# A change to a kernel

A Trainium2 kernel in raw Bass. Each change is traced through the code before it is run; then its result is given, and at the end why.

## The inputs

From the reference program:

~~~python
D_MODEL = 1024
BATCH = 1
SEQ = 512
DEPTH = 2
DEC_BATCH = 1
DEC_SEQ = 64
PAST_LEN = 512
CHUNK = 64
PLE_DIM = 256
HEAD_DIM = 64
NORM_EPS = 1e-6
NEG_BIG = -1e30
TINY = 1e-30
Q_BLOCK = 128
D_FF = 2816
MLA_HEADS = 6
MLA_Q_LORA = 256
MLA_KV_LORA = 128
MLA_NOPE = 64
MLA_ROPE = 32
MLA_V = 64
ROPE_BASE = 10000.0
SWA_HEADS = 6
SWA_KV_HEADS = 2
SWA_WINDOW = 128
SWA_WIN_CHUNKS = SWA_WINDOW // CHUNK
HG_HEADS = 4
HG_KEY = 64
HG_VAL = 64
MLA_IN = MLA_Q_LORA + MLA_KV_LORA + MLA_ROPE
SWA_IN = (SWA_HEADS + 2 * SWA_KV_HEADS) * HEAD_DIM
HG_IN = HG_HEADS * (2 * HG_KEY + 2 * HG_VAL)
D_IN = MLA_IN + SWA_IN + HG_IN
D_MIX = MLA_HEADS * MLA_V + SWA_HEADS * HEAD_DIM + HG_HEADS * HG_VAL
kernel_name = 'hybrid_mla_swa_hgrn2_streaming_step'
_drawn_inputs = setup_inputs
def setup_inputs(seed: int = 0) -> dict:
    key = jax.random.key(seed)
    ks = jax.random.split(key, 40)
    it = iter([ks[j] for j in range(40)])
    nrm = lambda shape, scale: jax.random.normal(next(it), shape, jnp.float32) * scale
    gain = lambda shape: 1.0 + 0.05 * jax.random.normal(next(it), shape, jnp.float32)
    return {
        'x_prompt': nrm((BATCH, SEQ, D_MODEL), 1.0),
        'x_sample': nrm((DEC_BATCH, DEC_SEQ, D_MODEL), 1.0),
        'p_prompt': nrm((DEPTH, BATCH, SEQ, PLE_DIM), 1.0),
        'p_sample': nrm((DEPTH, DEC_BATCH, DEC_SEQ, PLE_DIM), 1.0),
        'cache_mla_ckv': nrm((DEPTH, DEC_BATCH, PAST_LEN, MLA_KV_LORA), 1.0),
        'cache_mla_krope': nrm((DEPTH, DEC_BATCH, PAST_LEN, MLA_ROPE), 1.0),
        'cache_swa_k': nrm((DEPTH, DEC_BATCH, SWA_WINDOW, SWA_KV_HEADS, HEAD_DIM), 1.0),
        'cache_swa_v': nrm((DEPTH, DEC_BATCH, SWA_WINDOW, SWA_KV_HEADS, HEAD_DIM), 1.0),
        'state_hgrn': nrm((DEPTH, DEC_BATCH, HG_HEADS, HG_KEY, HG_VAL), 0.5),
        'ffn1_norm': gain((DEPTH, D_MODEL)),
        'ffn1_up': nrm((DEPTH, D_MODEL, 2 * D_FF), D_MODEL ** -0.5),
        'ffn1_down': nrm((DEPTH, D_FF, D_MODEL), D_FF ** -0.5),
        'mix_norm': gain((DEPTH, D_MODEL)),
        'w_in': nrm((DEPTH, D_MODEL, D_IN), D_MODEL ** -0.5),
        'mla_q_norm': gain((DEPTH, MLA_Q_LORA)),
        'mla_w_uq': nrm((DEPTH, MLA_Q_LORA, MLA_HEADS * (MLA_NOPE + MLA_ROPE)), MLA_Q_LORA ** -0.5),
        'mla_kv_norm': gain((DEPTH, MLA_KV_LORA)),
        'mla_w_ukv': nrm((DEPTH, MLA_KV_LORA, MLA_HEADS * (MLA_NOPE + MLA_V)), MLA_KV_LORA ** -0.5),
        'swa_sinks': nrm((DEPTH, SWA_HEADS), 0.5),
        'hg_lb_logits': nrm((DEPTH, HG_HEADS * HG_KEY), 0.5),
        'hg_out_norm': gain((DEPTH, HG_VAL)),
        'w_out': nrm((DEPTH, D_MIX, D_MODEL), D_MIX ** -0.5),
        'ffn2_norm': gain((DEPTH, D_MODEL)),
        'ffn2_up': nrm((DEPTH, D_MODEL, 2 * D_FF), D_MODEL ** -0.5),
        'ffn2_down': nrm((DEPTH, D_FF, D_MODEL), D_FF ** -0.5),
        'ple_norm': gain((DEPTH, D_MODEL)),
        'ple_gate': nrm((DEPTH, D_MODEL, D_MODEL), D_MODEL ** -0.5),
        'ple_proj': nrm((DEPTH, PLE_DIM, D_MODEL), PLE_DIM ** -0.5),
        'final_norm': gain((D_MODEL,)),
    }
def setup_inputs(seed=0):
    import zlib
    import numpy as np
    out = dict(_drawn_inputs(seed))
    spreads = {}
    factors = {'mla_q_norm': 8.0, 'swa_sinks': 8.0, 'hg_out_norm': 3.408, 'ple_norm': 4.861}
    for name, (base, spread) in spreads.items():
        noise = np.random.default_rng([zlib.crc32(name.encode()), seed]).standard_normal(out[name].shape)
        drawn = base * np.exp(spread * noise) if base else spread * noise
        out[name] = __import__('jax').numpy.asarray(drawn.astype(out[name].dtype))
    for name, factor in factors.items():
        out[name] = (out[name] * factor).astype(out[name].dtype)
    return out
~~~

## The kernel

This version passes the check below. Parts that the changes do not touch are left out, as marked.

~~~python
from contextlib import ExitStack
import numpy as np
import concourse.bass as bass
from concourse import mybir
F32 = mybir.dt.float32
F32R = mybir.dt.float32r
U8 = mybir.dt.uint8
ALU = mybir.AluOpType
ACT = mybir.ActivationFunctionType
AX = mybir.AxisListType
P = 128
DEPTH, D_MODEL, D_FF = 2, 1024, 2816
PROMPT, SAMPLE, PAST = 512, 64, 512
TOK = PROMPT + SAMPLE
HALF = TOK // 2
KD = D_MODEL // P
EPS, TINY = 1e-6, 1e-30
CHUNK_W = KD * P
FF_GROUPS = (8, 8, 6)
ROPE, NOPE = 32, 64
MLA_SCALE = (NOPE + ROPE) ** -0.5
SWA_SCALE = 64 ** -0.5
NEG = -1e30
FAR = 1e33
W_SLOTS, RAW_SLOTS, AHEAD = 4, 2, 3
LEVELS = 7
HG_CHUNK = 64
N_HG = TOK // HG_CHUNK
S_SAMPLE = N_HG
BLOCKS = ((0, 128), (128, 128), (256, 128), (384, 128), (512, 64))
W_IN = ("f0", "f1", "q0", "q1", "i0", "i1", "ckv", "kr", "cq0", "cq1", "swk", "swv", "g0", "g1",
        "swq0", "swq1", "swq2", "spare")
BESIDE = {"ckv": ("V0", "V1"), "kr": ("K0", "K1"), "cq0": ("D0", "D1"), "cq1": ("L0", "L1"), "swk": ("L2", "L3"),
          "swv": ("L4", "L5"), "g0": ("L6", "L7"), "g1": ("H0", "L8"), "swq0": ("L9", "L10"),
          "swq1": ("L11", "L12"), "swq2": ("L13", "H1")}
STEPS = [x for beside in BESIDE.values() for x in beside]
TAIL = list(BESIDE)
def levels_beside(at):
    if not 0 <= at < len(TAIL):
        return ()
    return tuple(int(x[1:]) for x in BESIDE[TAIL[at]] if x[0] == "L")
PAR = dict(mix=0, ffn2=8, ple=16, next=24, q_norm=32, kv_norm=34, hg_out=35, sink=36)
PAR_W = 42
def plan():
    chunks, uses, last_use = {}, {}, []
    def use(name):
        uses[name] = len(uses)
    def chunk(name, *made):
        chunks[name] = len(chunks)
        for m in made or (name,):
            use(m)
        last_use.append(len(uses) - 1)
    def ffn(f):
        for g, pairs in enumerate(FF_GROUPS):
            for q in range(2 * pairs):
                chunk(f"{f}.{g}.up{q}")
                if g == 0 and q == 1:
                    use(f"{f}.norm")
            for m in range(KD):
                chunk(f"{f}.{g}.down{m}")
# ... lines 61 to 87 left out
CH, US, LAST = plan()
N_CH = len(CH)
PAD_US = -len(US) % 4
N_US = len(US) + PAD_US
PAIRS, VARIANTS = 6, 5
MEAN_SQUARES, HEAD_NORM, HEAD_HI = 8, (15, 16, 18, 19), 21
UNITS = PAIRS * VARIANTS
PIECES = ("R", "K", "N", "E", "C", "V")
def unit(u):
    pair, v = divmod(u, VARIANTS)
    return ("swa" if pair < 3 else "mla"), pair % 3, v
def unit_keys(u):
    kind, _, v = unit(u)
    if kind == "swa":
        return (128, 256, 256, 256, 192)[v]
    return (128, 256, 384, 512, PAST + SAMPLE)[v]
def unit_tiles(u):
    kind, _, v = unit(u)
    if kind == "swa":
        return ((0,), (0, 1), (1, 2), (2, 3), (4, 5))[v]
    return ((0,), (0, 1), (0, 1, 2), (0, 1, 2, 3), (4, 5, 6, 7, 8))[v]
def opens_mla_pair(u):
    return u < UNITS and u % VARIANTS == 0 and unit(u)[0] == "mla"
def score_uses():
    uses = {}
    for u in range(UNITS):
        if u == MEAN_SQUARES + 3:
            for j in range(2):
                uses["M", j] = len(uses)
        if opens_mla_pair(u):
            for piece in PIECES:
                uses[piece, unit(u)[1]] = len(uses)
        uses["s", u] = len(uses)
    return uses
X = score_uses()
S_USES = len(X) // 2
assert len(X) % 2 == 0
def out_tile(pair):
    return (pair + 3) % 6
class Event:
    def __init__(self, ctx, nc, name, per, seed=0):
        self.sem = ctx.enter_context(nc.semaphore(name))
        self.per, self.seed = per, seed
    def at(self, layer, count, more=0):
        return layer * self.per + (count + self.seed) + more
def hybrid_step(nc, x_t, p_t, w_all, uq, ukv, par_d, logits_d, cos_sin, ident_d, ones_d, head_ones_d, comb_d,
# ... lines 134 to 136 left out
    with ctx:
        base = -(-nc.sbuf_base // 64) * 64
        top = [base]
        def place(name, shape, dt=F32, at=None):
            size = int(np.prod(shape[1:])) * (1 if dt == U8 else 4)
            offset = top[0] if at is None else at
            if at is None:
                top[0] += -(-size // 32) * 32
            return nc.alloc_sbuf_tensor_at(name, shape, dt, offset=offset)
        T_BYTES = TOK * 4
# ... lines 147 to 152 left out
        hid_hi = place("hid_hi", [P, KD, TOK], F32R)
        hid_lo_at = top[0]
        hid_lo = place("hid_lo", [P, KD, TOK], F32R)
        w_raw = place("w_raw", [P, RAW_SLOTS, CHUNK_W])
        w_hi = place("w_hi", [P, W_SLOTS, CHUNK_W], F32R)
        w_lo = place("w_lo", [P, W_SLOTS, CHUNK_W], F32R)
# ... lines 159 to 179 left out
        G = place("G", [P, 2, TOK])
# ... lines 181 to 189 left out
        V = place("V", [P, 2, N_HG, 64])
        S = place("S", [P, 2, N_HG + 2, 64])
# ... lines 192 to 205 left out
        A = place("A", [P, 2, N_HG, 64], at=hid_at + 3 * T_BYTES)
# ... lines 207 to 220 left out
        def over(name, shape):
            t = place(name, shape, at=off[0])
            off[0] += -(-int(np.prod(shape[1:])) * 4 // 32) * 32
            assert off[0] <= xg_end
            return t
# ... lines 226 to 232 left out
        ps = ctx.enter_context(nc.psum_tensor("ps", [P, 8, 512], F32))
        def slot(u):
            return ps[:, bank(u):bank(u) + 2, 0:HALF]
        def bank(u):
            return 2 * (u % (2 if beside_hgrn(u) else 4))
        def beside_hgrn(u):
            return US["ckv"] <= u <= US["swq2"]
        def hg_bank(name):
            return 4 + 2 * (STEPS.index(name) % 2)
        def hg_flat(name):
            b0 = hg_bank(name)
            return ps[:, b0:b0 + 2, :].rearrange("p a n -> p (a n)")
        def hg_chunks(b0, first, count):
            at = 64 * (first - 4 if first >= 4 else first)
            bank_no = b0 + (1 if first >= 4 else 0)
            return ps[:, bank_no, at:at + 64 * count]
        def blocks64(ap):
            return ap.rearrange("p (c t) -> p c t", t=HG_CHUNK)
        def halves(ap):
            return ap.rearrange("p (a n) -> p a n", a=2)
        def ev(name, per, seed=0):
            return Event(ctx, nc, name, per, seed)
# ... lines 255 to 257 left out
        made = ev("made", N_US, 8)
# ... lines 259 to 282 left out
        f_ln = ev("f_ln", 1)
        G_ready = ev("G_ready", 2 * N_HG)
        eG_ready = ev("eG_ready", 1)
        qG_ready = ev("qG_ready", 2)
        kd_diff = ev("kd_diff", 1)
        kd_exp = ev("kd_exp", 1)
        kd_ready = ev("kd_ready", 1)
        V_turned = ev("V_turned", 2)
        V_ready = ev("V_ready", 2)
        kd_turned = ev("kd_turned", 2)
        kdT_ready = ev("kdT_ready", 2)
        half_made = ev("half_made", 18)
        dS_made = ev("dS_made", 2)
        S_ready = ev("S_ready", 2 * N_HG)
        lv_diff = ev("lv_diff", 24)
        lv_exp = ev("lv_exp", 12)
        lv_qk = ev("lv_qk", 24)
        A_made = ev("A_made", 14)
        A_taken = ev("A_taken", 14)
        O_made = ev("O_made", 2)
        O_out = ev("O_out", 4)
        O_sq = ev("O_sq", 1)
        O_norm = ev("O_norm", 4)
        O_hi = ev("O_hi", 1)
        O_lo = ev("O_lo", 1)
        k_placed = ev("k_placed", 2)
        s_made = [ev(f"s_made{i}", S_USES) for i in range(2)]
        s_free = [ev(f"s_free{i}", 2 * S_USES, 2) for i in range(2)]
        scored = ev("scored", UNITS)
        bound_done = ev("bound_done", UNITS)
        exp_done = ev("exp_done", UNITS // 2)
        recip_done = ev("recip_done", UNITS)
        id_ready = ev("id_ready", UNITS)
        turned = ev("turned", UNITS)
        probT_ready = ev("probT_ready", UNITS)
        pv_done = ev("pv_done", UNITS)
        att_hi = ev("att_hi", PAIRS)
        att_lo = ev("att_lo", PAIRS)
        sample_half = ev("sample_half", 3)
        p_split = ev("p_split", 1)
        p_ready = ev("p_ready", 1)
        sig_done = ev("sig_done", 8)
        emb_mul = ev("emb_mul", 8)
        h_emb = ev("h_emb", 8)
        y_done = ev("y_done", 0)
        stored = ev("stored", 16 * 10)
        out_flat = ps[:, 4:6, :].rearrange("p a n -> p (a n)")[:, 0:TOK]
        block = ctx.enter_context(nc.Block())
        def exp_wait(engine, layer, u):
            if unit(u)[0] == "swa":
                engine.wait_ge(exp_done.sem, exp_done.at(layer, u + 1))
            else:
                slot_wait(engine, layer, X["s", u])
        def slot_wait(engine, layer, x):
            engine.wait_ge(s_free[x % 2].sem, s_free[x % 2].at(layer, 2 * (x // 2 + 1)))
        def made_wait(engine, layer, x):
            engine.wait_ge(s_made[x % 2].sem, s_made[x % 2].at(layer, x // 2 + 1))
        def s_pair(x):
            return ps[:, 2 * (x % 2):2 * (x % 2) + 2, :]
        def s_flat(x):
            return s_pair(x).rearrange("p a n -> p (a n)")
        def by_itself(engine):
            engine.sem_inc(passed.sem, 1)
        UP = [(f, g, pairs) for f in ("ffn1", "ffn2") for g, pairs in enumerate(FF_GROUPS)]
        def hid_before(f, g):
            return sum(FF_GROUPS[:g]) + (22 if f == "ffn2" else 0)
        @block.sync
        def _(sp):
            def load(layer, n, count):
                assert n % RAW_SLOTS == 0 and count % RAW_SLOTS == 0
                with sp.Fori(0, count // RAW_SLOTS) as i:
                    for s in range(RAW_SLOTS):
                        sp.wait_ge(wlo_ready.sem, layer * N_CH + (n + s + 1) + i * RAW_SLOTS)
                        sp.dma_start(w_raw[:, s, :], w_all[layer * N_CH + (n + s) + i * RAW_SLOTS]) \
                          .then_inc(raw_in[s].sem, 16)
            with sp.Fori(0, DEPTH) as L:
                load(L, 0, 16)
                sp.wait_ge(xg_ready.sem, xg_ready.at(L, 0))
                sp.dma_start(par[:, :], par_d[L]).then_inc(layer_in.sem, 16)
# ... lines 362 to 368 left out
                load(L, 16, n_mix - 16)
                sp.wait_ge(made.sem, made.at(L, US["swq2"] + 1))
                for a in range(2):
                    sp.dma_start(kT[64:96, a, PROMPT:PROMPT + PAST], krope_c[L]).then_inc(late_in.sem, 16)
# ... lines 373 to 400 left out
        def _(act):
# ... lines 402 to 407 left out
            def split_hi(layer, n, more=0):
                s = n % W_SLOTS
                act.wait_ge(raw_in[n % RAW_SLOTS].sem,
                            layer * raw_in[0].per + 16 * (n // RAW_SLOTS + 1) + more * (16 * 4 // RAW_SLOTS))
                free = LAST[n - 4] + 1 if n >= 4 else LAST[N_CH + n - 4] + 1 - len(US) - PAD_US
                act.wait_ge(made.sem, layer * N_US + (free + made.seed) + more * 4)
                act.activation(w_hi[:, s, :], w_raw[:, n % RAW_SLOTS, :], ACT.Copy).then_inc(whi_ready.sem, 1)
            def step(layer, n, more=0):
                split_hi(layer, n + AHEAD, more) if n + AHEAD < N_CH else split_hi(layer + 1, n + AHEAD - N_CH, more)
            def root(layer, use, scale, out, k):
                act.wait_ge(made.sem, made.at(layer, US[use] + 1))
                act.activation(halves(out), slot(US[use]), ACT.Sqrt, bias=eps[:, 0:1], scale=scale) \
                   .then_inc(root_done.sem, 1)
            def xg_split(t, gain):
                act.activation(xg_hi[:, t, :], h[:, t, :], ACT.Copy, scale=par[:, gain + t:gain + t + 1]) \
                   .then_inc(xhi_ready.sem, 1)
# ... lines 424 to 430 left out
            def ffn(L, f):
                for g, pairs in enumerate(FF_GROUPS):
                    c0, u0 = CH[f"{f}.{g}.up0"], US[f"{f}.{g}.up0"]
                    j0 = hid_before(f, g)
                    def two_pairs(i, c, u, tile, first):
                        for pr in range(2):
                            step(L, c + 2 * pr, i)
                            if first and pr == 0:
                                step(L, c + 1, i)
                                root(L, f"{f}.norm", 1.0, r[:, :], 0)
                            ug = u + 2 * pr + (1 if first and pr else 0)
                            act.wait_ge(drained.sem, drained.at(L, ug + 1, i * 4))
                            act.activation(gate[:, pr, :], gate[:, pr, :], ACT.Silu).then_inc(silu_done.sem, 1)
                            if not (first and pr == 0):
                                step(L, c + 2 * pr + 1, i)
                            act.wait_ge(prod_done.sem, prod_done.at(L, j0 + tile + pr + 1, i * 2))
                            act.activation(hid_hi[:, tile + pr + i * 2, :], val[:, pr, :], ACT.Copy) \
                               .then_inc(hidhi_ready.sem, 1)
                    if g == 0:
                        two_pairs(0, c0, u0, 0, True)
                        with act.Fori(0, pairs // 2 - 1) as i:
                            two_pairs(i, c0 + 4, u0 + 5, 2, False)
                    else:
                        with act.Fori(0, pairs // 2) as i:
                            two_pairs(i, c0, u0, 0, False)
                    d0, v0 = CH[f"{f}.{g}.down0"], US[f"{f}.{g}.down0"]
                    if g < len(FF_GROUPS) - 1:
                        with act.Fori(0, KD // 4) as i:
                            for q in range(4):
                                step(L, d0 + q, i)
                        continue
                    for m in range(KD):
                        step(L, d0 + m)
                        act.wait_ge(drained.sem, drained.at(L, v0 + m + 1))
                        if f == "ffn1" and m == 0:
                            act.wait_ge(layer_in.sem, layer_in.at(L, layer_in.per))
                        xg_split(m, PAR["mix"] if f == "ffn1" else PAR["ple"])
# ... lines 468 to 508 left out
            def to_head_rows(dst, j, name):
                src = hg_flat(name)
                for a in range(2):
                    rows = slice(64 * a, 64 * a + 64)
                    for half in range(2):
                        act.activation(dst[rows, j, half:8:2, :],
                                       src[64 * half:64 * half + 64, 0:512]
                                       .rearrange("p (b k) -> p b k", b=4)[:, :, 64 * a:64 * a + 64], ACT.Copy)
                    ins = act.activation(dst[rows, j, 8, :], src[0:64, 512 + 64 * a:512 + 64 * a + 64], ACT.Copy)
                return ins
            def exponent(L, n):
                j, lv = divmod(n, LEVELS)
                if lv:
                    act.wait_ge(lv_diff.sem, lv_diff.at(L, 2 * (n - j)))
                    act.activation(lv_e[:, n % 2, :], lv_e[:, n % 2, :], ACT.Exp).then_inc(lv_exp.sem, 1)
            def head_out(L, j):
                act.wait_ge(O_made.sem, O_made.at(L, j + 1))
                for first, count in ((0, 4), (4, 5)):
                    ins = act.activation(hk[:, j, 64 * first:64 * (first + count)],
                                         hg_chunks(hg_bank(f"H{j}"), first, count), ACT.Copy, scale=0.125)
                ins.then_inc(O_out.sem, 2)
# ... lines 530 to 570 left out
            def copy_t(L, u):
                v, n = unit(u)[2], len(unit_tiles(u))
                act.wait_ge(turned.sem, turned.at(L, u + 1))
                if u >= 2:
                    act.wait_ge(pv_done.sem, pv_done.at(L, u - 1))
                if v == 4:
                    act.activation(probT[0:64, u % 2, 1, 0:P], ps[0:64, 7, 0:P], ACT.Copy)
                    act.activation(probT[:, u % 2, 0, 0:P * (n - 1)], ps[:, 6, 0:P * (n - 1)], ACT.Copy) \
                       .then_inc(probT_ready.sem, 1)
                else:
                    act.activation(probT[:, u % 2, :, 0:P * n], ps[:, 6:8, 0:P * n], ACT.Copy) \
                       .then_inc(probT_ready.sem, 1)
            def outputs(L, pair):
                act.wait_ge(pv_done.sem, pv_done.at(L, VARIANTS * (pair + 1)))
                if pair == 3:
                    act.wait_ge(O_norm.sem, O_norm.at(L, 3))
                act.activation(hid_hi[:, out_tile(pair), :], out_flat, ACT.Copy).then_inc(att_hi.sem, 1)
            def attention(L):
                softmax_exp(L, 0)
# ... lines 590 to 592 left out
                for u in range(UNITS):
# ... lines 594 to 607 left out
                    if u == HEAD_HI:
                        act.wait_ge(O_norm.sem, O_norm.at(L, 4))
                        act.activation(hid_hi[:, 6:8, :], hk[:, :, :], ACT.Copy).then_inc(O_hi.sem, 1)
                outputs(L, PAIRS - 1)
            with act.Fori(0, DEPTH) as L:
# ... lines 613 to 630 left out
                for t in range(KD):
                    act.wait_ge(h_emb.sem, h_emb.at(L, t + 1))
                    xg_split(t, PAR["next"])
            act.wait_ge(made.sem, DEPTH * N_US + made.seed + 1)
            act.activation(halves(r[:, :]), slot(0), ACT.Sqrt, bias=eps[:, 0:1]).then_inc(root_done.sem, 1)
        @block.vector
        def _(dve):
# ... lines 638 to 640 left out
            def split_lo(layer, n, more=0):
                s = n % W_SLOTS
                dve.wait_ge(whi_ready.sem, whi_ready.at(layer, n + 1, more * 4))
                dve.tensor_tensor(w_lo[:, s, :], w_raw[:, n % RAW_SLOTS, :], w_hi[:, s, :].bitcast(F32),
                                  ALU.subtract).then_inc(wlo_ready.sem, 1)
            def step(layer, n, more=0):
                split_lo(layer, n + AHEAD, more) if n + AHEAD < N_CH else split_lo(layer + 1, n + AHEAD - N_CH, more)
            def inverse(layer, use, roots, out, early=None):
                dve.wait_ge(root_done.sem, root_done.at(layer, roots))
                if early is None:
                    dve.reciprocal(out, out).then_inc(drained.sem, 1)
                    dve.wait_ge(drained.sem, drained.at(layer, US[use] + 1))
                else:
                    dve.reciprocal(out, out).then_inc(inverted.sem, 1)
                    dve.wait_ge(inverted.sem, inverted.at(layer, early))
            def scaled(layer, u, out, more=0):
                dve.wait_ge(made.sem, made.at(layer, u + 1, more * 4))
                return dve.tensor_tensor(out, slot(u), halves(r[:, :]), ALU.mult)
            def xg_rest(layer, t, count, gain):
                dve.wait_ge(xhi_ready.sem, count)
                dve.scalar_tensor_tensor(xg_lo[:, t, :], h[:, t, :], par[:, gain + t:gain + t + 1],
                                         xg_hi[:, t, :].bitcast(F32), ALU.mult, ALU.subtract) \
                   .then_inc(xg_ready.sem, 1)
# ... lines 664 to 686 left out
            def ffn(L, f):
                roots = 1 if f == "ffn1" else 5
                for g, pairs in enumerate(FF_GROUPS):
                    c0, u0 = CH[f"{f}.{g}.up0"], US[f"{f}.{g}.up0"]
                    j0 = hid_before(f, g)
                    def two_pairs(i, c, u, tile, first):
                        for pr in range(2):
                            step(L, c + 2 * pr, i)
                            if first and pr == 0:
                                step(L, c + 1, i)
                                inverse(L, f"{f}.norm", roots, r[:, :], 1 if f == "ffn1" else 3)
                            ug = u + 2 * pr + (1 if first and pr else 0)
                            scaled(L, ug, halves(gate[:, pr, :]), i).then_inc(drained.sem, 1)
                            if not (first and pr == 0):
                                step(L, c + 2 * pr + 1, i)
                            scaled(L, ug + 1, halves(val[:, pr, :]), i) \
                                .then_inc(drained.sem, 2 if first and pr == 0 else 1)
                            j = j0 + tile + pr
                            dve.wait_ge(drained.sem, drained.at(L, ug + 2, i * 4))
                            dve.wait_ge(silu_done.sem, silu_done.at(L, j + 1, i * 2))
                            dve.tensor_tensor(val[:, pr, :], gate[:, pr, :], val[:, pr, :], ALU.mult) \
                               .then_inc(prod_done.sem, 1)
                            dve.wait_ge(hidhi_ready.sem, hidhi_ready.at(L, j + 1, i * 2))
                            dve.tensor_tensor(hid_lo[:, tile + pr + i * 2, :], val[:, pr, :],
                                              hid_hi[:, tile + pr + i * 2, :].bitcast(F32), ALU.subtract) \
                               .then_inc(hid_ready.sem, 1)
                    if g == 0:
                        two_pairs(0, c0, u0, 0, True)
                        with dve.Fori(0, pairs // 2 - 1) as i:
                            two_pairs(i, c0 + 4, u0 + 5, 2, False)
                    else:
                        with dve.Fori(0, pairs // 2) as i:
                            two_pairs(i, c0, u0, 0, False)
                    d0, v0 = CH[f"{f}.{g}.down0"], US[f"{f}.{g}.down0"]
                    def down(m, q, i):
                        dve.wait_ge(made.sem, made.at(L, v0 + q + 1, i * 4))
                        dve.scalar_tensor_tensor(halves(h[:, m, :]), slot(v0 + q), 0.5, halves(h[:, m, :]),
                                                 ALU.mult, ALU.add).then_inc(drained.sem, 1)
                    if g < len(FF_GROUPS) - 1:
                        with dve.Fori(0, KD // 4) as i:
                            for q in range(4):
                                step(L, d0 + q, i)
                                down(q + i * 4, q, i)
                        continue
                    gain, before = (PAR["mix"], 0) if f == "ffn1" else (PAR["ple"], 16)
                    for m in range(KD):
                        step(L, d0 + m)
                        down(m, m, 0)
                        if m:
                            xg_rest(L, m - 1, xhi_ready.at(L, before + m), gain)
                    xg_rest(L, KD - 1, xhi_ready.at(L, before + KD), gain)
            def gates(L):
                dve.wait_ge(f_exp.sem, f_exp.at(L, 1))
                dve.tensor_scalar(one_minus_lb[:, :], lb[:, :], -1.0, 1.0, ALU.mult, ALU.add) \
                   .then_inc(f_step.sem, 1)
                dve.tensor_scalar(fx[:, :, :], fx[:, :, :], 1.0, None, ALU.add).then_inc(f_step.sem, 1)
                dve.wait_ge(f_step.sem, f_step.at(L, 2))
                dve.reciprocal(fx[:, :, :], fx[:, :, :]).then_inc(f_step.sem, 1)
# ... lines 745 to 749 left out
                dve.tensor_scalar(hk[:, :, :], fx[:, :, :], -1.0, 1.0, ALU.mult, ALU.add).then_inc(f_step.sem, 1)
                dve.tensor_scalar(fx[:, :, :], fx[:, :, :], TINY, None, ALU.max).then_inc(f_step.sem, 1)
                dve.tensor_copy(lb[:, :], lb_next[:, :]).then_inc(f_step.sem, 1)
            def decays(L):
                dve.wait_ge(f_ln.sem, f_ln.at(L, 1))
                for j in range(2):
                    for t0 in range(0, TOK, HG_CHUNK):
                        t = slice(t0, t0 + HG_CHUNK)
                        dve.tensor_tensor_scan(G[:, j, t], fx[:, j, t], fx[:, j, t], 0.0, ALU.add, ALU.bypass) \
                           .then_inc(G_ready.sem, 1)
                dve.wait_ge(G_ready.sem, G_ready.at(L, G_ready.per))
                g = blocks64(G[:, :, :].rearrange("p j n -> p (j n)"))
                dve.tensor_tensor(blocks64(kd[:, :, :].rearrange("p j n -> p (j n)")),
                                  g[:, :, HG_CHUNK - 1:HG_CHUNK].to_broadcast([P, 2 * N_HG, HG_CHUNK]), g,
                                  ALU.subtract).then_inc(kd_diff.sem, 1)
            def decayed(L):
                dve.wait_ge(eG_ready.sem, eG_ready.at(L, 1))
                dve.wait_ge(silu_in.sem, silu_in.at(L, 1))
                dve.tensor_tensor(qG[:, :, :], hq[:, :, :], eG[:, :, :], ALU.mult).then_inc(qG_ready.sem, 1)
                dve.tensor_copy(e_end[:, :, :], eG[:, :, HG_CHUNK - 1:TOK:HG_CHUNK]).then_inc(qG_ready.sem, 1)
                dve.wait_ge(kd_exp.sem, kd_exp.at(L, 1))
                dve.tensor_tensor(kd[:, :, :], hk[:, :, :], kd[:, :, :], ALU.mult).then_inc(kd_ready.sem, 1)
            def mixer_inputs(L):
                for name in W_IN:
# ... lines 774 to 813 left out
                    elif name == "swk":
# ... lines 815 to 819 left out
                        to_parts(L, u, swk, PROMPT + 128)
                        dve.wait_ge(made.sem, made.at(L, US["kr.sum"] + 1))
                        dve.tensor_copy(halves(krs[64:96, :]),
                                        ps[64:96, bank(US["kr.sum"]):bank(US["kr.sum"]) + 2, 0:HALF]) \
# ... lines 824 to 834 left out
            def to_parts(L, u, dst, sample_at):
                dve.wait_ge(made.sem, made.at(L, u + 1))
                dve.tensor_tensor(dst[:, 0:HALF], ps[:, bank(u), 0:HALF], r[:, 0:HALF], ALU.mult)
                dve.tensor_tensor(dst[:, HALF:PROMPT], ps[:, bank(u) + 1, 0:PROMPT - HALF],
                                  r[:, HALF:PROMPT], ALU.mult)
                dve.tensor_tensor(dst[:, sample_at:sample_at + SAMPLE], ps[:, bank(u) + 1, PROMPT - HALF:HALF],
                                  r[:, PROMPT:], ALU.mult).then_inc(drained.sem, 1)
            def turned_values(L):
                u = US["swv.turn"]
                dve.wait_ge(made.sem, made.at(L, u + 1))
                dve.tensor_copy(swv[:, 0:4, :], ps[:, bank(u), :].rearrange("p (b k) -> p b k", b=4))
                dve.tensor_copy(swv[0:64, 5, :], ps[0:64, bank(u) + 1, 0:P]).then_inc(drained.sem, 1)
            def diff(L, n):
                j, lv = divmod(n, LEVELS)
# ... lines 849 to 883 left out
                def part(ap, second):
                    cut = slice(m // 2, m) if second else slice(0, m // 2)
                    return ap.rearrange("p (s t) -> p s t", t=m)[:, :, cut]
# ... lines 887 to 941 left out
            def bound(L, u):
# ... lines 943 to 969 left out
                dve.tensor_scalar(stat[:, b, 2:2 + n], stat[:, b, 0:n], -SWA_SCALE if kind == "swa" else -MLA_SCALE,
                                  None, ALU.mult).then_inc(bound_done.sem, 1)
            def invert(L, u):
                b, n = u % 2, 1 if unit(u)[2] == 4 else 2
                exp_wait(dve, L, u)
                if u >= 2:
                    dve.wait_ge(id_ready.sem, id_ready.at(L, u - 1))
                dve.reciprocal(stat[:, b, 6:6 + n], stat[:, b, 4:4 + n]).then_inc(recip_done.sem, 1)
            def outputs(L, pair):
                dve.wait_ge(att_hi.sem, att_hi.at(L, pair + 1))
                dve.tensor_tensor(hid_lo[:, out_tile(pair), :], out_flat,
                                  hid_hi[:, out_tile(pair), :].bitcast(F32), ALU.subtract).then_inc(att_lo.sem, 1)
            def attention(L):
                dve.wait_ge(c_norm.sem, c_norm.at(L, 5))
# ... lines 984 to 999 left out
            with dve.Fori(0, DEPTH) as L:
# ... lines 1001 to 1003 left out
                for m in range(KD):
                    step(L, CH[f"out{m}"])
                    u = US[f"out{m}"]
                    dve.wait_ge(made.sem, made.at(L, u + 1))
                    dve.tensor_tensor(halves(h[:, m, :]), slot(u), halves(h[:, m, :]), ALU.add) \
                       .then_inc(drained.sem, 1)
# ... lines 1010 to 1016 left out
                for half in range(2):
                    step(L, CH[f"proj{half}"])
                    for m in range(4):
                        u = US[f"proj{half}.{m}"]
                        dve.wait_ge(made.sem, made.at(L, u + 1))
                        dve.tensor_copy(halves(pp[:, m, :]), slot(u)).then_inc(drained.sem, 1)
                    for m in range(4 * half, 4 * half + 4):
# ... lines 1024 to 1044 left out
        def _(pool):
            def square(t, sq_count, acc_count):
                if t == 0:
                    pool.tensor_tensor(acc[:, :], h[:, 0, :], h[:, 0, :], ALU.mult).then_inc(acc_done.sem, 1)
                    return
                pool.wait_ge(acc_done.sem, acc_count)
                pool.tensor_tensor(sq[:, :], h[:, t, :], h[:, t, :], ALU.mult).then_inc(sq_done.sem, 1)
                pool.wait_ge(sq_done.sem, sq_count)
                pool.tensor_tensor(acc[:, :], acc[:, :], sq[:, :], ALU.add).then_inc(acc_done.sem, 1)
            def squares(L, set_no, wait, norm):
                for t in range(KD):
                    wait(t)
                    if t == 0:
                        pool.wait_ge(made.sem, made.at(L, US[norm] + 1))
                    square(t, sq_done.at(L, 7 * set_no + t), acc_done.at(L, 8 * set_no + t))
            def scale_identity(L, u):
                b, n = u % 2, 1 if unit(u)[2] == 4 else 2
                if u == 0:
                    pool.wait_ge(k_placed.sem, k_placed.at(L, 2))
                else:
                    pool.wait_ge(id_ready.sem, id_ready.at(L, u))
                if u >= 2:
                    pool.wait_ge(turned.sem, turned.at(L, u - 1))
                pool.wait_ge(recip_done.sem, recip_done.at(L, u + 1))
                pool.tensor_tensor(scaled_id[:, b, 0:n, :], ident[:, :].unsqueeze(1).to_broadcast([P, n, P]),
                                   stat[:, b, 6:6 + n].unsqueeze(2).to_broadcast([P, n, P]), ALU.mult) \
                    .then_inc(id_ready.sem, 1)
# ... lines 1072 to 1074 left out
            with pool.Fori(0, DEPTH) as L:
                squares(L, 0, lambda t: pool.wait_ge(drained.sem, drained.at(L, US[f"ffn1.2.down{t}"] + 1)),
                        "ffn1.norm")
                pool.wait_ge(made.sem, made.at(L, US["mix.norm"] + 1))
                pool.wait_ge(drained.sem, drained.at(L, US["ckv"] + 1))
                for lo, hi, to in ((0, PROMPT, 0), (PROMPT, TOK, PROMPT + PAST)):
                    c = ckv[:, to:to + hi - lo]
                    pool.tensor_tensor(acc[:, lo:hi], c, c, ALU.mult).then_inc(c_sq.sem, 1)
                for j, dst in enumerate((sq, cq1_sq)):
                    pool.wait_ge(drained.sem, drained.at(L, US[f"cq{j}"] + 1))
                    pool.tensor_tensor(dst[:, :], cq[:, j, :], cq[:, j, :], ALU.mult).then_inc(c_sq.sem, 1)
                pool.wait_ge(drained.sem, drained.at(L, US["swq2"] + 1))
                by_itself(pool)
                for lo, hi, to in ((0, PROMPT, 0), (PROMPT, TOK, PROMPT + PAST)):
                    pool.tensor_copy(kT[64:96, :, to:to + hi - lo],
                                     krs[64:96, lo:hi].unsqueeze(1).to_broadcast([32, 2, hi - lo])) \
                        .then_inc(k_placed.sem, 1)
                for u in range(UNITS):
                    scale_identity(L, u)
                squares(L, 1, lambda t: pool.wait_ge(drained.sem, drained.at(L, US[f"out{t}"] + 1)), "cq.norm")
                squares(L, 2, lambda t: pool.wait_ge(drained.sem, drained.at(L, US[f"ffn2.2.down{t}"] + 1)),
                        "ffn2.norm")
                squares(L, 3, lambda t: pool.wait_ge(h_emb.sem, h_emb.at(L, t + 1)), "ple.norm")
        @block.tensor
        def _(pe):
            pe.sem_inc(made.sem, made.seed)
            for parity in range(2):
                pe.sem_inc(s_free[parity].sem, 2)
            def ready(layer, n, u, more=0):
                pe.wait_ge(wlo_ready.sem, wlo_ready.at(layer, n + 1, more * 4))
                free(layer, u, more)
            def free(layer, u, more=0):
                slots = 2 if beside_hgrn(u) else 4
                pe.wait_ge(drained.sem, drained.at(layer, u + 1 - slots, more * 4))
            def dense(n, u, src_hi, src_lo, kts, w_at=lambda k: k * P, wait=None):
                s = n % W_SLOTS
                for k in kts:
                    if wait is not None:
                        wait(k)
                    wh, wl = (w[:, s, w_at(k):w_at(k) + P] for w in (w_hi, w_lo))
                    for i, (w, m) in enumerate(((wh, src_hi), (wh, src_lo), (wl, src_hi))):
                        for c in range(2):
                            ins = pe.matmul(ps[:, bank(u) + c, 0:HALF], w, m[:, k, c * HALF:(c + 1) * HALF],
                                            start=(k == kts[0] and i == 0), stop=(k == kts[-1] and i == 2))
                return ins
            def norm(layer, use, acc_count):
                u = US[use]
                free(layer, u)
                pe.wait_ge(acc_done.sem, acc_count)
                for c in range(2):
                    ins = pe.matmul(ps[:, bank(u) + c, 0:HALF], ones[:, :], acc[:, c * HALF:(c + 1) * HALF],
                                    start=True, stop=True)
                ins.then_inc(made.sem, 1)
            KT = tuple(range(KD))
            def xg_wait(count):
                return lambda k: pe.wait_ge(xg_ready.sem, count + k)
            def ffn(L, f):
                set_no = 0 if f == "ffn1" else 2
                for g, pairs in enumerate(FF_GROUPS):
                    c0, u0 = CH[f"{f}.{g}.up0"], US[f"{f}.{g}.up0"]
                    def four(i, c, u, first):
                        for q in range(4):
                            uq_ = u + q + (1 if first and q > 1 else 0)
                            ready(L, c + q, uq_, i)
                            wait = xg_wait(L * 32 + (8 * set_no + 1)) if first and q == 0 else None
                            dense(c + q, uq_, xg_hi, xg_lo, KT, wait=wait).then_inc(made.sem, 1)
                            if first and q == 1:
                                norm(L, f"{f}.norm", L * 32 + 8 * (set_no + 1))
                    if g == 0:
                        four(0, c0, u0, True)
                        with pe.Fori(0, pairs // 2 - 1) as i:
                            four(i, c0 + 4, u0 + 5, False)
                    else:
                        with pe.Fori(0, pairs // 2) as i:
                            four(i, c0, u0, False)
                    d0, v0 = CH[f"{f}.{g}.down0"], US[f"{f}.{g}.down0"]
                    j0 = hid_before(f, g)
                    with pe.Fori(0, KD // 4) as i:
                        for q in range(4):
                            ready(L, d0 + q, v0 + q, i)
                            wait = (lambda k: pe.wait_ge(hid_ready.sem, hid_ready.at(L, j0 + k + 1))) \
                                if q == 0 else None
                            dense(d0 + q, v0 + q, hid_hi, hid_lo, tuple(range(pairs)), wait=wait) \
                                .then_inc(made.sem, 1)
            def mixer_inputs(L):
                for name in W_IN:
# ... lines 1161 to 1165 left out
                    ready(L, n, u)
                    wait = xg_wait(L * 32 + 9) if name == "f0" else None
                    dense(n, u, xg_hi, xg_lo, KT, wait=wait).then_inc(made.sem, 1)
                    if name == "f1":
                        norm(L, "mix.norm", L * 32 + 16)
                    if name == "cq1":
                        small_sum(L, "ckv.norm", [acc[:, :]], ones[:, :], c_sq.at(L, 2))
                    if name == "swk":
# ... lines 1174 to 1176 left out
                        for c in range(2):
                            ins = pe.matmul(ps[0:96, bank(u) + c, 0:HALF], comb[0:64, 0, 0:96],
                                            kr[0:64, c * HALF:(c + 1) * HALF], start=True, stop=True)
                        ins.then_inc(made.sem, 1)
                        small_sum(L, "cq.norm", [sq[:, :], cq1_sq[:, :]], ones[:, :], c_sq.at(L, 4))
                    if name == "g0":
# ... lines 1183 to 1185 left out
                        by_itself(pe)
                        turn_blocks(swvT[:, :], bank(u)).then_inc(made.sem, 1)
                    for beside in BESIDE.get(name, ()):
                        hgrn(L, beside)
            def turn_blocks(src, b0):
                for b, (t0, tn) in enumerate(BLOCKS):
                    ins = pe.transpose(ps[0:tn, b0 + b // 4, P * (b % 4):P * (b % 4) + P], src[:, t0:t0 + tn],
                                       ident[:, :])
                return ins
            def small_sum(L, use, srcs, lhs, count):
                u = US[use]
                free(L, u)
                pe.wait_ge(c_sq.sem, count)
                for i, src in enumerate(srcs):
                    for c in range(2):
                        ins = pe.matmul(ps[:, bank(u) + c, 0:HALF], lhs, src[:, c * HALF:(c + 1) * HALF],
                                        start=(i == 0), stop=(i == len(srcs) - 1))
                ins.then_inc(made.sem, 1)
            def hgrn(L, name):
                kind, n = name[0], int(name[1:])
# ... lines 1206 to 1214 left out
                if kind == "D":
                    pe.wait_ge(kdT_ready.sem, kdT_ready.at(L, n + 1))
                    by_itself(pe)
                    by_half(L, 9 * n, lambda a, rows, c: state_parts(n, b0, rows, c)).then_inc(dS_made.sem, 1)
                if kind == "L":
                    level(L, n, b0)
# ... lines 1221 to 1225 left out
                if kind == "H":
                    pe.wait_ge(A_taken.sem, A_taken.at(L, LEVELS * (n + 1)))
                    by_itself(pe)
                    by_half(L, 9 * n + 8, lambda a, rows, c: heads(n, b0, rows, c)).then_inc(O_made.sem, 1)
            def by_half(L, at, half):
                for step_no in range(2):
# ... lines 1232 to 1243 left out
            def half_count(at):
                order = [9 * int(x[1:]) if x[0] == "D" else 9 * int(x[1:]) + 8 if x[0] == "H" else
                         9 * (int(x[1:]) // LEVELS) + 1 + int(x[1:]) % LEVELS for x in STEPS if x[0] in "DLH"]
                return order.index(at) + 1
            def hg_out(b0, rows, c):
                return hg_chunks(b0, c, 1)[rows, :]
            def state_parts(j, b0, rows, c):
                return pe.matmul(hg_out(b0, rows, c), kdT[rows, j, c, :], V[rows, j, c, :], start=True, stop=True)
            def level(L, n, b0):
# ... lines 1253 to 1264 left out
                by_itself(pe)
                def half(a, rows, c):
                    t = slice(64 * c, 64 * c + 64)
                    return pe.matmul(hg_out(b0, rows, c), k[rows, t], q[rows, t], start=True, stop=True)
                by_half(L, 9 * j + 1 + lv, half).then_inc(A_made.sem, 1)
            def heads(j, b0, rows, c):
                out = hg_out(b0, rows, c)
                ins = pe.matmul(out, V[rows, j, c, :], A[rows, j, c, :], start=True, stop=(c == 0))
                if c:
                    state = S[rows, j, c - 1 if c < N_HG - 1 else S_SAMPLE, :]
                    ins = pe.matmul(out, state, qG[rows, j, 64 * c:64 * c + 64], start=False, stop=True)
                return ins
            def mean_squares(L):
                pe.wait_ge(O_sq.sem, O_sq.at(L, 1))
                for j in range(2):
                    x = X["M", j]
                    b0 = take_slot(L, x)
                    for c in range(2):
                        ins = pe.matmul(ps[:, b0 + c, 0:HALF], head_ones[:, :],
                                        tmp[:, j, c * HALF:(c + 1) * HALF], start=True, stop=True)
                    ins.then_inc(s_made[x % 2].sem, 1)
            def take_slot(L, x):
                pe.wait_ge(s_free[x % 2].sem, s_free[x % 2].at(L, 2 * (x // 2)))
                return 2 * (x % 2)
# ... lines 1289 to 1293 left out
                def query(x, cols):
                    b0 = take_slot(L, x)
                    for k in range(2):
                        for c in range(2):
                            ins = pe.matmul(ps[:, b0 + c, 0:HALF], uq_w[:, k, pr, cols],
                                            cq[:, k, c * HALF:(c + 1) * HALF], start=(k == 0), stop=(k == 1))
                    ins.then_inc(s_made[x % 2].sem, 1)
# ... lines 1301 to 1378 left out
                        rows = slice(64 * a, 64 * a + 64)
                        values = (swv if kind == "swa" else mv[pr % 2])[0:kn, t, rows]
                        if v == 4:
                            src = probT[0:kn, u % 2, 1 if last else 0, (0 if last else P * i) + 64 * a:
                                        (0 if last else P * i) + 64 * a + 64]
                            to = ps[rows, 5, 0:64]
                        else:
                            src, to = probT[:, u % 2, a, P * i:P * i + P], ps[rows, 4, P * v:P * v + P]
                        ins = pe.matmul(to, values, src, start=(i == 0), stop=last)
                ins.then_inc(pv_done.sem, 1)
            def attention(L):
                scores(L, 2)
                turn(L, 0)
                for u in range(UNITS):
                    opens = opens_mla_pair(u + 3) or u == MEAN_SQUARES
                    if opens and u + 1 < UNITS:
                        turn(L, u + 1)
                    if u == MEAN_SQUARES:
                        mean_squares(L)
                    if opens_mla_pair(u + 3):
                        project(L, unit(u + 3)[1])
                    if u + 3 < UNITS:
                        scores(L, u + 3)
                    if not opens and u + 1 < UNITS:
                        turn(L, u + 1)
                    weigh(L, u)
            pe.wait_ge(const_in.sem, 16 * 9)
            with pe.Fori(0, DEPTH) as L:
                ffn(L, "ffn1")
                mixer_inputs(L)
                attention(L)
                mixed = (3, 4, 5, 6, 7, 0, 1, 2)
                assert US["out0"] % 4 != 2
                def split(k):
                    if k == mixed[0]:
                        pe.wait_ge(att_lo.sem, att_lo.at(L, PAIRS - 1))
                        pe.wait_ge(O_lo.sem, O_lo.at(L, 1))
                    if k == mixed[-1]:
                        pe.wait_ge(att_lo.sem, att_lo.at(L, PAIRS))
                for m in range(KD):
                    ready(L, CH[f"out{m}"], US[f"out{m}"])
                    dense(CH[f"out{m}"], US[f"out{m}"], hid_hi, hid_lo, mixed,
                          wait=split if m == 0 else None).then_inc(made.sem, 1)
                ffn(L, "ffn2")
                pe.wait_ge(p_ready.sem, p_ready.at(L, 1))
                for half in range(2):
                    n = CH[f"proj{half}"]
                    for m in range(4):
                        u = US[f"proj{half}.{m}"]
                        ready(L, n, u)
                        dense(n, u, p_hi, p_lo, (0, 1), lambda k, m=m: (2 * m + k) * P).then_inc(made.sem, 1)
                    for m in range(4 * half, 4 * half + 4):
                        u = US[f"gate{m}"]
                        ready(L, CH[f"gate{m}"], u)
                        last = PAD_US if m == KD - 1 else 0
                        dense(CH[f"gate{m}"], u, xg_hi, xg_lo, KT,
                              wait=xg_wait(L * 32 + 25) if m == 0 else None).then_inc(made.sem, 1 + last)
                        if m == 0:
                            norm(L, "ple.norm", L * 32 + 32)
            pe.wait_ge(acc_done.sem, DEPTH * 32 + 8)
            pe.wait_ge(drained.sem, DEPTH * N_US + 1)
            for c in range(2):
                ins = pe.matmul(ps[:, c, 0:HALF], ones[:, :], acc[:, c * HALF:(c + 1) * HALF],
                                start=True, stop=True)
            ins.then_inc(made.sem, 1)
def _chunk(w):
    return w.reshape(-1, P, w.shape[1]).transpose(1, 0, 2).reshape(P, -1)
def _weights(a):
    out = np.zeros((DEPTH * N_CH + AHEAD, P, CHUNK_W), np.float32)
    for i in range(DEPTH):
        def put(name, block):
            out[i * N_CH + CH[name], :, :block.shape[1]] = block
        for f in ("ffn1", "ffn2"):
            up, down = a[f + "_up"][i], a[f + "_down"][i]
            j = 0
            for g, pairs in enumerate(FF_GROUPS):
                for q in range(pairs):
                    put(f"{f}.{g}.up{2 * q}", _chunk(up[:, P * (j + q):P * (j + q + 1)]))
                    put(f"{f}.{g}.up{2 * q + 1}", _chunk(up[:, D_FF + P * (j + q):D_FF + P * (j + q + 1)]))
                for m in range(KD):
                    put(f"{f}.{g}.down{m}", _chunk(down[P * j:P * (j + pairs), P * m:P * (m + 1)]))
                j += pairs
# ... lines 1461 to 1474 left out
        order = list(range(384))
# ... lines 1476 to 1487 left out
def _rows(v):
    return v.reshape(-1, P).T
# ... lines 1490 to 1518 left out
def kernel(**inputs):
# ... lines 1520 to 1522 left out
    def tokens(prompt, sample):
        both = np.concatenate([prompt, sample], axis=0).T
        return both.reshape(-1, P, TOK).transpose(1, 0, 2)
# ... lines 1526 to 1564 left out
    args = {k: nc.dram_tensor(k, v.shape, mybir.dt.from_np(v.dtype), kind="ExternalInput").ap()
            for k, v in feed.items()}
    args |= {k: nc.dram_tensor(k, s, F32, kind="ExternalOutput").ap() for k, s in outs.items()}
# ... lines 1568 to 1580 left out
~~~

## The check

Each version is built for the chip and then run in the instruction-level simulator with its race detector on. The run must end, and the outputs must be finite and agree with the reference within bounds. A version can fail by a data race, a semaphore race, a deadlock, NaN or inf, wrong values, a read of memory that it has not written, or a refusal by the build. The simulator fills memory that was never written with NaN and refuses most reads of bytes that still belong to an earlier tile. The race detector takes semaphore waits and drains, with what follows from them, as order. Queue order serves between TensorE's matmuls and transposes, except in the row-tile case below; on another engine it does not order a compute instruction's write after an earlier compute instruction's read, whatever the distance. It also counts as data races, when nothing orders them, two engines on one PSUM bank and 32-partition quadrant, reads included; two matmuls from different row tiles of one tiling mode into one bank and quadrant; and two Pool instructions in which different Q7 cores both read or both write the same 16 partitions, the cores being counted from each operand's start partition. A wait on an engine's compute instruction covers its earlier compute instructions. Most reads of SBUF or PSUM bytes last written under another tensor's name are refused, padding included.

## Change 1, to the kernel above

~~~diff
--- before.py
+++ after.py
@@ -319,6 +319,7 @@
         att_hi = ev("att_hi", PAIRS)
         att_lo = ev("att_lo", PAIRS)
         sample_half = ev("sample_half", 3)
+        out_half = ev("out_half", KD)
         p_split = ev("p_split", 1)
         p_ready = ev("p_ready", 1)
         sig_done = ev("sig_done", 8)
@@ -1117,6 +1118,13 @@
                             ins = pe.matmul(ps[:, bank(u) + c, 0:HALF], w, m[:, k, c * HALF:(c + 1) * HALF],
                                             start=(k == kts[0] and i == 0), stop=(k == kts[-1] and i == 2))
                 return ins
+            def half_dense(m, a, k, i, c, order):
+                s, rows = CH[f"out{m}"] % W_SLOTS, slice(64 * a, 64 * a + 64)
+                w = (w_hi, w_hi, w_lo)[i][rows, s, P * k:P * k + P]
+                x = (hid_hi, hid_lo, hid_hi)[i][rows, k, c * HALF:(c + 1) * HALF]
+                return pe.matmul(ps[:, bank(US[f"out{m}"]) + c, 0:HALF], w, x,
+                                 start=(a == 0 and k == order[0] and i == 0),
+                                 stop=(a == 1 and k == order[-1] and i == 2))
             def norm(layer, use, acc_count):
                 u = US[use]
                 free(layer, u)
@@ -1415,10 +1423,25 @@
                         pe.wait_ge(O_lo.sem, O_lo.at(L, 1))
                     if k == mixed[-1]:
                         pe.wait_ge(att_lo.sem, att_lo.at(L, PAIRS))
-                for m in range(KD):
-                    ready(L, CH[f"out{m}"], US[f"out{m}"])
-                    dense(CH[f"out{m}"], US[f"out{m}"], hid_hi, hid_lo, mixed,
-                          wait=split if m == 0 else None).then_inc(made.sem, 1)
+                for stage in range(KD + 1):
+                    if stage < KD:
+                        ready(L, CH[f"out{stage}"], US[f"out{stage}"])
+                    if stage:
+                        pe.wait_ge(out_half.sem, out_half.at(L, stage))
+                    by_itself(pe)
+                    for k in mixed:
+                        if stage == 0:
+                            split(k)
+                            by_itself(pe)
+                        for i in range(3):
+                            for c in range(2):
+                                for a in range(2):
+                                    if 0 <= stage - a < KD:
+                                        ins = half_dense(stage - a, a, k, i, c, mixed)
+                                        if a == 0 and k == mixed[-1] and i == 2 and c == 1:
+                                            ins.then_inc(out_half.sem, 1)
+                    if stage:
+                        ins.then_inc(made.sem, 1)
                 ffn(L, "ffn2")
                 pe.wait_ge(p_ready.sem, p_ready.at(L, 1))
                 for half in range(2):
~~~

### Trace

1. The diff, hunk by hunk.
 - Semaphores: adds `out_half = ev("out_half", KD)`, 8 counts a layer, seed 0.
 - PE helpers: adds `half_dense`, a matmul over 64 contraction rows (`64*a` to `64*a+63`) into all 128 partitions of a bank of `out{m}`. It reads `w_hi`, `w_lo`, `hid_hi` and `hid_lo`.
 - PE main: the loop of eight `dense` calls becomes nine stages. Stage s runs rows 0-63 of `out{s}` beside rows 64-127 of `out{s-1}`. It touches `made`, `out_half`, `passed` and the waits of `ready` and `split`.

2. Counts of `out_half`. The increment sits under `a == 0 and k == mixed[-1] and i == 2 and c == 1`, with `0 <= stage < KD`, so stages 0 to 7 give one each. The wait is `out_half.at(L, stage)`.
 - L=0: stage 1 waits for 1 and stage 8 waits for 8.
 - L=1: stage 1 waits for 9, which is 8 from L=0 plus stage 0 of L=1. Stage 8 waits for 16.
 The increment always comes one stage before its wait on the same queue, so the wait can be met. Only PE increments it, and no count is ambiguous.

3. Counts of `made`. The old loop gave one for each m, eight in all. Is the `ins` after the loops the right one? The innermost loop is over `a`; for stages 1 to 8 the last issued matmul has k=2, i=2, c=1, a=1, of `out{stage-1}`. In stage 8 only a=1 passes the guard. In stage 0 `if stage:` suppresses the increment. Eight increments result, in m order, each on the final matmul of its output. Later `made.at` values stay valid.

4. Row tiles and PSUM banks. `bank(u)` is `2*(u % 4)` here, as the outputs are past `swq2`. The numbering in `plan` is left out in part, but eight successive chunks each with one use follow from the old loop's use of the names; call the first u0. Stage s writes slot u0+s (a=0) and slot u0+s-1 (a=1), which are different bank pairs.
 - Does a=1 of `out{s}` in stage s+1 meet a=0 of the same banks from stage s? The wait for `out_half` = s+1 falls between them, and the increment is on a=0's last matmul; a wait covers earlier ones. Closed.
 - Might that wait bind only the first matmul of the stage, which is of row tile 0, while row tile 1 runs on? `by_itself(pe)`, a `sem_inc`, comes after the wait and before any matmul, so the queue stops there for both tiles. Closed.
 - Stage s+1's a=0 writes slot s+1 while stage s's a=1 may still be writing slot s-1: two apart modulo 4, hence disjoint.
 - Slot reuse: `out4` takes the banks of `out0`. `ready` at stage 4 waits for `drained` of `out0`; DVE drained it after `made` of `out0`, set by row tile 1 at the end of stage 1. Both tiles are thus ordered before it.
 The Trainium skill's PSUM page calls two row tiles in one bank and quadrant at once a collision; no such pair remains unordered.

5. Accumulation bits. `start` is true for a=0, k=3, i=0, for c=0 and c=1 alike, so each of the two banks is opened once. Every other matmul has start false, row tile 1's included. The PSUM page states that `first_mm` clears only the bank holding the output, over the quadrants written. The group opened on slot s therefore cannot clear slot s-1. Row tile 1 adds to bits set in the previous stage, so `out{m}` = rows 0-63 plus rows 64-127 over eight k and three products: 24 products of each half, the full sum. `stop` comes at a=1, k=2, i=2.

6. Waits that went with the removed `dense`. `wait=split if m == 0` ran `split` before each k of `out0`. Now stage 0 calls `split(k)` for all eight k, so at k=3 `att_lo` of 5 pairs and `O_lo` are met, and at k=2 `att_lo` of 6. Row 64-127 reads and the later outputs come after all of these. Are the attention banks safe? `assert US["out0"] % 4 != 2` keeps `out0` off banks 4-5, which the last `att_hi` and `att_lo` read. The output that takes them starts at stage 1 or later, after the k=2 wait of stage 0. The old order is kept.

7. Weight slots, now held for two stages. Chunk `out{m}` is read in stages m and m+1. `split_hi` of chunk n waits for `made` of chunk n-4, which is now raised only after row tile 1's reads, and row tile 0's are covered by `out_half`. No early overwrite.

8. Can the longer hold deadlock? At stage s, `ready` needs chunk `out{s}`, split by ACT and DVE in `step(out{s-3})`. ACT needs `made` of `out{s-4}`, raised at stage s-3. DVE reaches that step after it has drained `out{s-4}`.
 - s=4: chunk `out4` needs `made` of `out0`, raised at stage 1. The drain of `out0` is also available.
 - s=7: needs `out3`, raised at stage 4.
 - Into ffn2: `ffn2.0.up0` is split in `step(out5)`, which needs `made` of `out4`, raised at stage 5. `step(out7)` needs `out6`, raised at stage 7.
 No wait points forward. Pool's squares follow `drained` and hold nothing of PE's nine stages.

9. DVE reads against PE writes. DVE adds slot `out{m}` to `h` after `made` of m, at stage m+1. Stage m+2 writes slots m+2 and m+1, and stage m+3 slots m+3 and m+2; slot m is written again at stage m+4 behind `drained`. No shared bank.

10. Operands. In `half_dense` the weights are `[64, 128]` and the moving operand `[64, 288]`, both on the same rows, starting at 0 or 64; 288 fp32 fits a bank. The TensorE page allows start partitions 0/32/64/96. Is F32R on a 64-row tile refused? The printed 64-row matmuls, such as `heads`, use fp32 tensors, and the Trainium skill states no bar on float32r there. All rows are written: attention fills `hid_hi` and `hid_lo` tiles over 128 partitions, with `O_hi` and `O_lo` for tiles 6-7, and `w_hi`/`w_lo` are written whole.

11. Hand-over to ffn2. `ffn2.0.up0` uses slot u0+8 modulo 4, that of `out4`, behind `drained` of `out4`. `hid_hi` is rewritten only after a `prod_done` that follows `made` of ffn2 matmuls, and DVE has by then also waited for `made` of `out7`, which covers both halves' reads. The extra `sem_inc` on `passed` has no printed waiter.

12. Weighing. The riskiest access is row tile 1's accumulation into the banks row tile 0 has just filled; `pe.wait_ge(out_half.sem, out_half.at(L, stage))`, with `by_itself(pe)` after it, closes it. Bank rotation, counts, weight slots and attention waits also close. The residue is how a 64-row float32r matmul is taken. The forecast is a pass.

Verdict before the run: it passes the check (chance of passing: 84 in 100).

### Result

The version passed the check. It also gave the right result on a Trainium2 chip.

## Why change 1 passed

A near version failed with a data race:

~~~text
PsumBankConflict: PSUM bank conflict (core 0): PE WRITE(ps) and the earlier PE WRITE(ps) both use PSUM bank 6, partitions 0-31, and nothing orders them: the earlier instruction is PE instruction #4827 and engine PE is only synchronized with PE instructions through #4780. PSUM collision: two Tensor Engine matmuls from different row tiles (stationary operands at SBUF partitions 0 and 64, tiling mode 64x128) write the same PSUM bank quadrant (partitions 0-127 and 0-127) without ordering. The PE array runs different row tiles of one tiling mode concurrently; on trn2 this is NRT error 1004 (PSUM_COLLISION) at 4 or more fp32 columns per matmul and silently wrong sums at 1-2 columns.
[cut]
~~~

From that version to this one:

~~~diff
--- before.py
+++ after.py
@@ -320,4 +320,5 @@
         att_lo = ev("att_lo", PAIRS)
         sample_half = ev("sample_half", 3)
+        out_half = ev("out_half", KD)
         p_split = ev("p_split", 1)
         p_ready = ev("p_ready", 1)
@@ -1426,4 +1427,6 @@
                     if stage < KD:
                         ready(L, CH[f"out{stage}"], US[f"out{stage}"])
+                    if stage:
+                        pe.wait_ge(out_half.sem, out_half.at(L, stage))
                     by_itself(pe)
                     for k in mixed:
@@ -1436,4 +1439,6 @@
                                     if 0 <= stage - a < KD:
                                         ins = half_dense(stage - a, a, k, i, c, mixed)
+                                        if a == 0 and k == mixed[-1] and i == 2 and c == 1:
+                                            ins.then_inc(out_half.sem, 1)
                     if stage:
                         ins.then_inc(made.sem, 1)
~~~

The edit keeps two outputs in flight: stage s runs rows 0-63 of `out{s}` beside rows 64-127 of `out{s-1}`. Each output's second half adds into the banks that its first half filled one stage earlier, from another row tile. The easiest place to break is that hand-over.

The rule comes from the message and the Trainium skill's PSUM page: different row tiles of one tiling mode run concurrently and must not write one bank and quadrant unordered. TensorE queue order does not serve there.

What holds it is `pe.wait_ge(out_half.sem, out_half.at(L, stage))`, met by `ins.then_inc(out_half.sem, 1)` on the first half's last matmul (k=2, i=2, c=1). `by_itself(pe)` follows the wait.

The near version lacked the event, the wait and the increment, but had `by_itself(pe)`, which waits for nothing. Its message names bank 6, stationary operands at partitions 0 and 64, and PE ordered with itself only through #4780, short of the earlier write #4827. The earlier write is likely the a=0 half of an output and the later one its a=1 half; the message gives no stage.

Within a stage the two tiles use neighbouring slots, so their banks differ. A slot returns four outputs later, behind the `drained` wait in `ready`.

The trace in hindsight. The forecast was right. Step 4 decided it: it asked whether a=1 of `out{s}` meets a=0 in the same banks and closed it with the `out_half` wait, the very line the near version lacked. Recounted: 8 increments of `out_half` a layer, waits for 1 to 8 and then 9 to 16; eight `made` increments; 24 products per half.



Step 4's slot numbers rest partly on `plan`, left out in part, as it says. Step 10 left open whether a 64-row float32r matmul is accepted; the simulator pass and the right result on the chip settle it for this shape.

To carry over. When a contraction is split into row tiles of one tiling mode that accumulate into one PSUM bank and quadrant, check that a semaphore wait covering the first tile's last matmul, or an explicit drain, stands before the second tile's first write.
